# A change to a kernel

A Trainium2 kernel in raw Bass. Each change is traced through the code before it is run; then its result is given, and at the end why.

## The inputs

From the reference program:

~~~python
D_MODEL = 1024
BATCH = 1
SEQ = 1024
DEPTH = 1
DEC_BATCH = 1
DEC_SEQ = 32
PAST_LEN = 512
CHUNK = 64
D_LRU = 1024
N_LRU_BLOCKS = 8
LRU_BLOCK = D_LRU // N_LRU_BLOCKS
CONV_WIDTH = 4
LRU_C = 8.0
N_RET_HEADS = 8
RET_QK_DIM = 128
RET_V_DIM = 128
D_RET_QK = N_RET_HEADS * RET_QK_DIM
D_RET_V = N_RET_HEADS * RET_V_DIM
ROPE_BASE = 10000.0
N_GROUPS = 4
EXPERTS_PER_GROUP = 8
N_EXPERTS = N_GROUPS * EXPERTS_PER_GROUP
TOP_K = 2
D_EXPERT = 512
MOE_BLOCK = 128
EPS = 1e-6
IN_WIDTHS = (D_LRU, D_LRU, D_RET_QK, D_RET_QK, D_RET_V, D_RET_V, D_MODEL, D_MODEL)
D_IN = sum(IN_WIDTHS)
kernel_name = "hybrid_rglru_retention_hmoe_stream_step"
~~~

The reference program's inputs, by name, type and shape:

~~~text
x_prompt: float32 [1, 1024, 1024]
x_sample: float32 [1, 32, 1024]
cache_conv: float32 [1, 1, 3, 1024]
state_lru: float32 [1, 1, 1024]
state_ret: float32 [1, 1, 8, 128, 128]
norm_mix_g: float32 [1, 1024]
w_in: float32 [1, 1024, 8192]
conv_w: float32 [1, 4, 1024]
conv_b: float32 [1, 1024]
lru_wa: float32 [1, 8, 128, 128]
lru_ba: float32 [1, 1024]
lru_wx: float32 [1, 8, 128, 128]
lru_bx: float32 [1, 1024]
lru_lambda: float32 [1, 1024]
ret_gn_g: float32 [1, 1024]
w_lru_o: float32 [1, 1024, 1024]
w_ret_o: float32 [1, 1024, 1024]
w_out: float32 [1, 1024, 1024]
norm_ffn_g: float32 [1, 1024]
w_router_group: float32 [1, 1024, 4]
b_router_group: float32 [1, 4]
w_router_expert: float32 [1, 1024, 32]
b_router_expert: float32 [1, 32]
w_exp_gate: float32 [1, 32, 1024, 512]
w_exp_up: float32 [1, 32, 1024, 512]
w_exp_down: float32 [1, 32, 512, 1024]
norm_final_g: float32 [1024]
~~~

## The kernel

This version passes the check below. Parts that the changes do not touch are left out, as marked.

~~~python
from contextlib import ExitStack
import numpy as np
import concourse.bass as bass
from concourse import mybir
F32 = mybir.dt.float32
F32R = mybir.dt.float32r
U32 = mybir.dt.uint32
I32 = mybir.dt.int32
ALU = mybir.AluOpType
ACT = mybir.ActivationFunctionType
AX = mybir.AxisListType
ds = bass.ds
P = 128
D = 1024
KD = D // P
SEQ = 1024
DEC = 32
PAST = 512
T = SEQ + DEC
NT = SEQ // P
NTILE = NT + 1
CT = 3
CW = T // CT
CONV = 4
PAD = CONV - 1
XP = PAD + SEQ + PAD + DEC
XC = XP - PAD
S0 = SEQ + PAD
CHUNK = 64
HEADS = 8
GROUPS = 4
PER_GROUP = 8
E = GROUPS * PER_GROUP
FE = 512
KF = FE // P
CHUNK_W = 4 * FE
SLOTS = 96
# ... lines 38 to 45 stand in the diff
TB_SIN = TB_COS + T
TB_MASK = TB_SIN + T
TB_QDEC = TB_MASK + HEADS * P
TB_KDEC = TB_QDEC + HEADS * P
TB_KDECS = TB_KDEC + HEADS
TB_GT = TB_KDECS + HEADS
TB_GS = TB_GT + HEADS
TB_N = TB_GS + HEADS
CN_ID = 0
CN_TRI = CN_ID + P
# ... lines 56 to 60 left out
LOG_TERMS = 9
def shape_tables():
# ... lines 63 to 71 left out
    scale = float(P) ** -0.5
# ... lines 73 to 97 left out
class Steps:
    def __init__(self, eng, sem, base=0):
        self.eng, self.sem, self.base, self.n = eng, sem, base, 0
    def did(self, ins):
        ins.then_inc(self.sem, 1)
        self.n += 1
    def wait(self):
        self.eng.wait_ge(self.sem, self.base + self.n)
    def link(self, ins):
        self.did(ins)
        self.wait()
class Mixer:
    def __init__(self, nc, ctx, R):
        self.nc, self.passed = nc, R.passed
        sb = lambda n, s, d=F32: ctx.enter_context(nc.sbuf_tensor(n, s, d))
        sem = lambda n: R.spend(ctx.enter_context(nc.semaphore(f"job_{n}")))
        self.xn_hi = sb("xn_hi", [P, KD, T], F32R)
        self.xn_lo = sb("xn_lo", [P, KD, T], F32R)
        self.u = R.u[:].rearrange("p (k t) -> p k t", k=KD)
        self.w_raw = [sb(f"w_raw{s}", [P, KD, P]) for s in range(2)]
        self.w_hi = [sb(f"w_hi{s}", [P, KD, P], F32R) for s in range(2)]
# ... lines 119 to 125 stand in the diff
        self.tile_done = [sem(f"tile_done{s}") for s in range(2)]
        self.tile_free = [sem(f"tile_free{s}") for s in range(2)]
    def bank_set(self, ctx, s):
        return [ctx.enter_context(self.nc.psum_tensor(f"job_ps{s}{c}", [P, 512], F32)) for c in range(CT)]
class Jobs:
    def __init__(self, M, before):
        self.M, self.before = M, before
    def load(self, sp, s, turn, src):
        M, turn = self.M, turn + self.before
        if not (isinstance(turn, int) and turn == 0):
            wait_alone(sp, M.split_done[s], turn, M.passed)
        sp.dma_start(M.w_raw[s][:], src.rearrange("(k p) n -> p k n", p=P)).then_inc(M.raw_in[s], 16)
    def split(self, pool, s, turn):
        M, turn = self.M, turn + self.before
        pool.wait_ge(M.raw_in[s], turn * 16 + 16)
        if not (isinstance(turn, int) and turn == 0):
            wait_alone(pool, M.tile_done[s], turn * CT, M.passed)
        pool.tensor_copy(M.w_hi[s][:], M.w_raw[s][:]).then_inc(M.hi_done[s], 1)
        pool.wait_ge(M.hi_done[s], turn + 1)
        pool.tensor_tensor(M.w_lo[s][:], M.w_raw[s][:], M.w_hi[s][:].bitcast(F32),
                           ALU.subtract).then_inc(M.split_done[s], 1)
    def column(self, pe, s, turn, c, x_hi, x_lo, before_k=lambda k: None):
        M, turn = self.M, turn + self.before
        pe.wait_ge(M.split_done[s], turn + 1)
        if not (isinstance(turn, int) and turn == 0):
            pe.wait_ge(M.tile_free[s], turn * CT + (c + 1 - CT))
        cols = slice(c * CW, (c + 1) * CW)
        out = M.psum[s][c][:, 0:CW]
        for k in range(KD):
            before_k(k)
            pe.matmul(out, M.w_hi[s][:, k, :], x_hi[:, k, cols], start=(k == 0), stop=False)
            pe.matmul(out, M.w_hi[s][:, k, :], x_lo[:, k, cols], start=False, stop=False)
            mm = pe.matmul(out, M.w_lo[s][:, k, :], x_hi[:, k, cols], start=False, stop=(k == KD - 1))
        mm.then_inc(M.tile_done[s], 1)
    def product(self, pe, s, turn, x_hi, x_lo, after=lambda c: None):
        for c in range(CT):
            self.column(pe, s, turn, c, x_hi, x_lo)
            after(c)
    def tile_ready(self, eng, s, turn, c):
        eng.wait_ge(self.M.tile_done[s], (turn + self.before) * CT + c + 1)
    def tile_taken(self, eng, s, turn, c):
        eng.wait_ge(self.M.tile_free[s], (turn + self.before) * CT + c + 1)
    def taken(self, eng, s, turn):
        eng.wait_ge(self.M.tile_free[s], (turn + self.before) * CT + CT)
# ... lines 170 to 327 stand in the diff
        sb = lambda n, s, d=F32: ctx.enter_context(nc.sbuf_tensor(n, s, d))
        sem = lambda n: R.spend(keep.enter_context(nc.semaphore(f"lru_{n}")))
        psum = M.psum
        pg = [ctx.enter_context(nc.psum_tensor(f"lru_pg{g}", [P, 512], F32)) for g in range(2)]
        xp = sb("conv_in", [P, XP])
        xc = sb("conv_out", [P, XC])
        wg = sb("w_gates", [P, 2, P])
        r = sb("r_gate", [P, XC])
        tl = sb("tanh_la", [P, XC])
        gl, ig = [None, None], [None, None]
        gl[0], ig[0] = sb("gelu_gate0", [P, T]), sb("i_gate0", [P, XC])
        a = sb("decay_a", [P, XC])
        mu = sb("mult", [P, XC])
        hs = sb("hidden", [P, XC])
        gl[1], ig[1] = sb("gelu_gate1", [P, T]), sb("i_gate1", [P, XC])
        wg_in = sem("wg_in")
        conv_step = sem("conv_step")
        xc_done = sem("xc_done")
        gate_done = sem("gate_done")
        gate_free = [sem(f"gate_free{g}") for g in range(2)]
        a_out = sem("a_out")
        tl_out = sem("tl_out")
        m2_done = sem("m2_done")
        mult_out = sem("mult_out")
        chain = sem("chain")
        u_done = sem("u_done")
        xp_set = sem("xp_set")
        CG = XC // CT
# ... lines 356 to 358 left out
        w_in = A["w_in"][0]
    def sync(sp):
        def gates(n):
            if n:
                sp.wait_ge(gate_done, n * (2 * CT))
            for g, name in enumerate(("lru_wa", "lru_wx")):
                sp.dma_start(wg[:, g, :], A[name][0, n, :, :]).then_inc(wg_in, 16)
        def load(s, n):
            J.load(sp, s, n, w_in[:, n * P + s * D:n * P + s * D + P] if n < KD else following[s])
        gates(0)
        load(0, 1)
        load(1, 1)
        for n in range(1, KD):
            load(0, n + 1)
            gates(n)
            load(1, n + 1)
    def gpsimd(pool):
        for n in range(1, KD + 1):
            for s in range(2):
                J.split(pool, s, n)
    def tensor(pe):
        def gates(n, c):
            if c == 0:
                pe.wait_ge(wg_in, n * 32 + 32)
                pe.wait_ge(xc_done, n + 1)
            for g in range(2):
                if n or c:
                    pe.wait_ge(gate_free[g], n * CT + c)
# ... lines 387 to 393 stand in the diff
            gates(LAST, c)
        J.product(pe, 0, KD, M.xn_hi, M.xn_lo)
    def scalar(act):
        def conv_input(n):
            if n:
                act.wait_ge(conv_step, n * CONV_STEPS)
            act.activation(xp[:, PAD + SEQ:PAD + SEQ + PAD],
                           R.par[:, PR_CACHE:PR_CACHE + 24].rearrange("p (j n) -> p j n", n=KD)[:, :, n], ACT.Copy)
            for c in range(CT):
                J.tile_ready(act, 0, n, c)
                lo, hi = c * CW, min((c + 1) * CW, SEQ)
                ins = act.activation(xp[:, PAD + lo:PAD + hi], psum[0][c][:, 0:hi - lo], ACT.Copy)
                if hi - lo < CW:
                    ins = act.activation(xp[:, PAD + S0:XP], psum[0][c][:, hi - lo:CW], ACT.Copy)
# ... lines 408 to 415 left out
        def sigmoids(n):
            for c in range(CT):
                for g, (dst, bias) in enumerate(((r, PR_BA), (ig[n % 2], PR_BX))):
                    act.wait_ge(gate_done, n * (2 * CT) + 2 * c + g + 1)
                    act.activation(dst[:, c * CG:(c + 1) * CG], pg[g][:, 0:CG], ACT.Sigmoid,
                                   bias=R.par[:, n + bias:n + bias + 1]).then_inc(gate_free[g], 1)
        def decay(n):
            act.wait_ge(gate_free[0], n * CT + CT)
            if n:
                act.wait_ge(u_done, n)
            act.activation(a[:], r[:], ACT.Exp, scale=R.lam_neg[:, n:n + 1]).then_inc(a_out, 1)
            act.activation(tl[:], r[:], ACT.Tanh, scale=R.lam_pos[:, n:n + 1]).then_inc(tl_out, 1)
# ... lines 428 to 430 left out
        for n in range(KD):
# ... lines 432 to 436 left out
            act.activation(mu[:], mu[:], ACT.Sqrt).then_inc(mult_out, 1)
            if n < LAST:
                gelu(n + 1)
    def vector(dve):
        stage = R.stage[:].rearrange("p (j n) -> p j n", n=KD)
        def conv(n):
            st = Steps(dve, conv_step, n * CONV_STEPS)
            J.taken(dve, 0, n)
            if n:
                dve.wait_ge(gate_done, n * (2 * CT))
# ... lines 447 to 458 left out
        def mult(n):
# ... lines 460 to 463 left out
            dve.wait_ge(gate_free[1], n * CT + CT)
# ... lines 465 to 467 left out
            dve.scalar_tensor_tensor(out=mu[:], in0=mu[:], scalar=1.0, in1=tl[:],
                                     op0=ALU.add, op1=ALU.mult).then_inc(m2_done, 1)
        def scan(n):
# ... lines 471 to 483 left out
            dve.tensor_tensor(M.u[:, n, SEQ:T], gl[n % 2][:, SEQ:T], hs[:, S0:XC], ALU.mult).then_inc(u_done, 1)
# ... lines 485 to 504 left out
def merge(nc, keep, A, R, J, tag, gate_col, w_out_name, src, dst, following, before, pe_between=lambda pe, c: None,
          entry=None):
    M = J.M
    with ExitStack() as ctx:
        sb = lambda n, s, d=F32: ctx.enter_context(nc.sbuf_tensor(f"{tag}_{n}", s, d))
        sem = lambda n: R.spend(keep.enter_context(nc.semaphore(f"{tag}_{n}")))
        psum = M.psum
# ... lines 512 to 527 left out
    def sync(sp):
# ... lines 529 to 535 left out
        def load_old(j):
            if src is not None:
                sp.dma_start(old[:], src[j]).then_inc(old_in, 16)
# ... lines 539 to 544 left out
        for j in range(KD):
            load_gate(j + 3) if j + 3 <= KD + 1 else None
            load_out(j + 2) if j + 2 < KD else None
            if j == KD - 2 and not following:
                sp.wait_ge(u_split, KD)
                for k in range(KD):
                    sp.dma_start(R.u[:, k * D:(k + 1) * D], A["w_out"][0][k * P:(k + 1) * P, :]).then_inc(R.w_out_in, 16)
            sp.wait_ge(m_done, j * CT + CT)
# ... lines 553 to 555 left out
    def gpsimd(pool):
        for j in range(KD):
            J.split(pool, *out_at(j))
            if j + 2 < KD:
                J.split(pool, *gate_at(j + 2))
            elif following:
                J.split(pool, 1, j + 1)
    def tensor(pe):
        def split_of(k):
            pe.wait_ge(u_split, k + 1)
        J.product(pe, *gate_at(1), M.xn_hi, M.xn_lo, lambda c: pe_between(pe, c))
        for j in range(KD):
            J.column(pe, *out_at(j), 0, u_hi, u_lo, before_k=split_of if j == 0 else lambda k: None)
            for c in range(1, CT):
                J.column(pe, *out_at(j), c, u_hi, u_lo)
            if j + 2 < KD:
                J.product(pe, *gate_at(j + 2), M.xn_hi, M.xn_lo)
            elif following and j + 2 == KD:
                J.product(pe, 1, KD - 1, M.xn_hi, M.xn_lo)
    def scalar(act):
        def sigmoid(j):
            if j >= 2:
                act.wait_ge(m_stored[j % 2], 16 * (j // 2))
            s, turn = gate_at(j)
            for c in range(CT):
                J.tile_ready(act, s, turn, c)
                act.activation(sg[j % 2][:, c * CW:(c + 1) * CW], psum[s][c][:, 0:CW],
                               ACT.Sigmoid).then_inc(M.tile_free[s], 1)
        sigmoid(0)
        before.after_first_gate(act)
        for k in range(KD):
            before.u_hi_free(act, k)
            act.activation(u_hi[:, k, :], M.u[:, k, :], ACT.Copy).then_inc(u_hi_done, 1)
        for j in range(1, KD):
            sigmoid(j)
# ... lines 591 to 596 left out
    def vector(dve):
        u_lo_part(dve, before.late_k)
        for j in range(KD):
            m = sg[j % 2]
            s, turn = out_at(j)
            for c in range(CT):
                cols = slice(c * CW, (c + 1) * CW)
# ... lines 604 to 617 left out
class Turns:
# ... lines 619 to 622 left out
    def __init__(self, nc, ctx, keep, R):
        self.passed = R.passed
        self.bank = [ctx.enter_context(nc.psum_tensor(f"ret_turn{b}", [P, 4, P], F32)) for b in range(2)]
        self.free = [R.spend(keep.enter_context(nc.semaphore(f"ret_turn_free{b}"))) for b in range(2)]
        self.done = {s: R.spend(keep.enter_context(nc.semaphore(f"ret_{s}_done"))) for s in ("sc", "o", "vt", "ot", "kt", "kv")}
    def at(self, kind, h, stage, c):
# ... lines 629 to 634 left out
        before = sum(bank_of[p] == bank for p in mine[:mine.index((stage, c))])
# ... lines 636 to 640 left out
        b, before = self.at(kind, h, stage, c)
# ... lines 642 to 644 left out
    def ready(self, eng, kind, h, head, stage, c):
        wait_alone(eng, self.done[stage], head * 3 + c + 1, self.passed)
        b, _ = self.at(kind, h, stage, c)
        return self.bank[b], self.free[b]
    def taken(self, eng, kind, h, stage, c):
        b, before = self.at(kind, h, stage, c)
# ... lines 651 to 653 left out
def retention(nc, keep, A, R, J, out_prompt, out_sample, following, earlier):
    M = J.M
    with ExitStack() as ctx:
        sb = lambda n, s, d=F32: ctx.enter_context(nc.sbuf_tensor(f"ret_{n}", s, d))
        sem = lambda n: R.spend(keep.enter_context(nc.semaphore(f"ret_{n}")))
        psum = M.psum
# ... lines 660 to 664 left out
        tb = sb("tables", [P, TB_N])
        state = sb("states", [P, NTILE, P])
        pt = sb("scores", [P, NTILE, P])
# ... lines 668 to 671 left out
        on = sb("out_tokens", [P, NTILE, P])
# ... lines 673 to 689 left out
        w_in = A["w_in"][0]
        STATE_STEPS = NT + 1
        STATS_STEPS = 2 * NTILE + 1
        ROPE_STEPS = 7
        cols = lambda t: slice(t * P, (t + 1) * P) if t < NT else slice(SEQ, T)
        rows = lambda t: P if t < NT else DEC
# ... lines 696 to 726 left out
    def gpsimd(pool):
        with pool.Fori(0, HEADS) as h:
            for n in range(2, 6):
                J.split(pool, n % 2, h * 2 + n // 2)
# ... lines 731 to 825 left out
    def deviation(act, head):
        act.wait_ge(centred, (head + 1) * NTILE)
        act.activation(sd[:], mv[:, :, 1:2].rearrange("p t o -> p (t o)"), ACT.Sqrt,
                       bias=R.eps[:]).then_inc(sd_out, 1)
    def scalar(act):
        def take(s, turn, dst, func, after=lambda c: None):
# ... lines 832 to 999 left out
EARLY, LATE = slice(0, 6), slice(6, NTILE)
class Router:
    def __init__(self, nc, ctx, R, H):
        sb = lambda n, s, d=F32: ctx.enter_context(nc.sbuf_tensor(f"rt_{n}", s, d))
        sem = lambda n: ctx.enter_context(nc.semaphore(f"rt_{n}"))
# ... lines 1005 to 1022 left out
        before = sb("before", [P, NTILE + 1, E])
# ... lines 1024 to 1031 left out
        ones = sb("ones", [1, E])
# ... lines 1033 to 1038 left out
        g_in = sem("g_in")
# ... lines 1040 to 1051 left out
        st = Steps(None, step)
# ... lines 1053 to 1113 left out
        def vector(dve):
            choose(dve, LATE)
            place(dve, LATE)
            weigh_gates(dve, st)
            dve.wait_ge(slots_turned, 1)
            st.did(dve.tensor_scalar(slot_none[:], self.pm, 0.5, NOWHERE, ALU.is_lt, ALU.mult))
            st.link(dve.tensor_copy(slot_f[:], self.pm))
            st.link(dve.scalar_tensor_tensor(out=slot_f[:], in0=slot_f[:], scalar=-1.0, in1=slot_none[:],
                                             op0=ALU.add, op1=ALU.add))
            dve.tensor_copy(H.slots[:], slot_f[:]).then_inc(self.slots_done, 1)
            self.steps = st
# ... lines 1125 to 1156 left out
        def scalar(act):
            act.wait_ge(st_turned, 1)
            act.activation(H.small[:], pst, ACT.Copy).then_inc(self.st_out, 1)
            act.wait_ge(g_in, 2)
            act.activation(g_exp[:], g_exp[:], ACT.Exp).then_inc(exp_out, 1)
            act.wait_ge(d_in, 2)
            act.activation(ratio[:], ratio[:], ACT.Exp).then_inc(exp_out, 1)
# ... lines 1164 to 1188 left out
        def tensor(pe):
            pe.transpose(pst, R.stage[:], R.ident[:]).then_inc(st_turned, 1)
            pe.wait_ge(self.st_out, 1)
            pe.wait_ge(in_slot_done, 2)
            for k in range(2):
                slots_of(pe, EARLY, k)
            pe.wait_ge(took_done, 2)
            n = LATE.start * E
            pe.matmul(pr[:, n:], R.const[:, CN_ONE:CN_ONE + P],
                      before[:, LATE.start:NTILE + 1].rearrange("p t e -> p (t e)"), start=True, stop=False)
            pe.matmul(pr[:, n:NTILE * E], R.const[:, CN_TRI:CN_TRI + P], took[:, LATE].rearrange("p t e -> p (t e)"),
                      start=False, stop=True).then_inc(rank_done, 1)
            for k in range(2):
                pe.wait_ge(in_slot_done, 3 + k)
                mm = slots_of(pe, LATE, k)
            mm.then_inc(slots_turned, 1)
# ... lines 1205 to 1210 left out
def out_proj(nc, A, R, H, router, merged, xf_rows, h_rows):
    with ExitStack() as ctx:
        sb = lambda n, s, d=F32: ctx.enter_context(nc.sbuf_tensor(f"op_{n}", s, d))
        sem = lambda n: ctx.enter_context(nc.semaphore(f"op_{n}"))
        ps = lambda n, s: ctx.enter_context(nc.psum_tensor(f"op_{n}", s, F32))
        XR = H.XR
        w_raw = [R.u[:, k * D:(k + 1) * D] for k in range(KD)]
        w_hi = sb("w_hi", [P, KD, D], F32R)
        w_lo = sb("w_lo", [P, KD, D], F32R)
# ... lines 1220 to 1226 left out
        ss, rms, rstd = (sb(n, [P, NTILE]) for n in ("sum_sq", "rms", "rstd"))
        g_ffn = sb("g_ffn", [P, D])
        po = [ps(f"out{n}", [P, 512]) for n in range(2)]
        pt = [ps(f"turned{n}", [P, 4, P]) for n in range(2)]
# ... lines 1231 to 1234 left out
        x_in = [sem(f"x_in{b}") for b in range(XR)]
# ... lines 1236 to 1239 left out
        sq_done, rms_done = sem("sq_done"), sem("rms_done")
        rstd_done = sem("rstd_done")
        xf_done = sem("xf_done")
        turned = sem("turned")
# ... lines 1244 to 1248 left out
        rows = lambda t: P if t < NT else DEC
# ... lines 1250 to 1352 left out
                def split(t):
                    b, n = t % 2, rows(t)
                    act.wait_ge(m_in[b], 16 * (t // 2) + 16)
                    if t >= 2:
                        act.wait_ge(out_done[1], t - 1)
                    act.activation(m_hi[b][:, :, 0:n], m_raw[b][:, :, 0:n], ACT.Copy).then_inc(m_hi_done, 1)
# ... lines 1359 to 1390 left out
                def split(t):
                    b, n = t % 2, rows(t)
                    dve.wait_ge(m_hi_done, t + 1)
                    dve.tensor_tensor(m_lo[b][:, :, 0:n], m_raw[b][:, :, 0:n], m_hi[b][:, :, 0:n].bitcast(F32),
                                      ALU.subtract).then_inc(m_lo_done, 1)
# ... lines 1396 to 1429 left out
class Chunks:
    RAW = 8
    SPLIT = 3
# ... lines 1433 to 1438 left out
def experts(nc, A, R, H, router, xf_rows, h_rows, outs):
    with ExitStack() as ctx:
        sb = lambda n, s, d=F32: ctx.enter_context(nc.sbuf_tensor(f"ex_{n}", s, d))
        sem = lambda n: ctx.enter_context(nc.semaphore(f"ex_{n}"))
        ps = lambda n, s: ctx.enter_context(nc.psum_tensor(f"ex_{n}", s, F32))
        SPLIT, RAW, AT, N_CHUNKS = Chunks.SPLIT, Chunks.RAW, Chunks.AT, len(Chunks.ORDER)
        y_prompt, y_sample, conv_p, lru_p, conv_s, lru_s = outs
        w_hi = [sb(f"w_hi{c}", [P, CHUNK_W], F32R) for c in range(SPLIT)]
        w_lo = [sb(f"w_lo{c}", [P, CHUNK_W], F32R) for c in range(SPLIT)]
# ... lines 1448 to 1456 left out
        py = [ps(f"y{m}", [P, 512]) for m in range(2)]
        slot_ident = R.ident[0:SLOTS, 0:SLOTS]
        hi_done, lo_done, used = sem("hi_done"), sem("lo_done"), sem("used")
# ... lines 1460 to 1475 left out
        ov_w_in, ov_x_in = osem("w_in"), osem("x_in")
# ... lines 1477 to 1481 left out
        fsem = lambda n: ctx.enter_context(nc.semaphore(f"fi_{n}"))
        fin = [R.u[:, t * D:(t + 1) * D] for t in range(NT)] + [H.more[:, 0:D]]
        warm = sb("fi_warm", [1, 1])
        junk, g_fin = sb("fi_square", [P, D]), sb("fi_g", [P, D])
        ss, rms, rstd = (sb(f"fi_{n}", [P, NTILE]) for n in ("sum_sq", "rms", "rstd"))
        h_in = [fsem(f"h_in{t}") for t in range(NTILE)]
        g_in, st_stored, out_stored = fsem("g_in"), fsem("st_stored"), fsem("out_stored")
        sq_done, rms_done, rstd_done, out_done = fsem("sq_done"), fsem("rms_done"), fsem("rstd_done"), fsem("out_done")
        n_rows = lambda t: P if t < NT else DEC
# ... lines 1491 to 1508 left out
        with nc.Block() as block:
            @block.sync
            def _(sp):
# ... lines 1512 to 1524 left out
                def each(i):
                    e = listed(sp, i)
                    sp.wait_ge(ov_weighed, i * (2 * NTILE) + 2)
                    for dst, name in ((ov_wg, "w_exp_gate"), (ov_wu, "w_exp_up"), (ov_wd, "w_exp_down")):
                        src = A[name][0, ds(e, 1)].rearrange("o (k p) n -> p (o k) n", p=P)
# ... lines 1530 to 1548 left out
            def _(pool):
# ... lines 1550 to 1553 left out
                def load(e):
                    b = e % XE
                    if e >= XE:
                        pool.wait_ge(x_turned, 2 * (e - XE) + 2)
                        rows_of(e)
                    pool.wait_ge(row_set, e + 1)
                    pool.indirect_dma_start(
                        out=xe[b][0:SLOTS, :], out_offset=None, in_=xf_rows,
                        in_offset=bass.IndirectOffsetOnAxis(ap=row[e % ROWS][:], axis=0),
                        bounds_check=T - 1, oob_is_err=False).then_inc(xe_in[b], 16)
# ... lines 1564 to 1598 left out
            def _(pe):
# ... lines 1600 to 1611 left out
                def up_or_gate(e, out, cs):
                    for i, c in enumerate(cs):
                        n = AT[e, c]
                        pe.wait_ge(lo_done, n + 1)
                        hi = w_hi[n % SPLIT][:].rearrange("p (k n) -> p k n", k=4)
                        lo = w_lo[n % SPLIT][:].rearrange("p (k n) -> p k n", k=4)
# ... lines 1618 to 1628 left out
                def down(e):
                    pe.wait_ge(h_lo_done, e + 1)
                    pe.wait_ge(y_done, N2 * e)
                    for i, c in enumerate((4, 5)):
                        n = AT[e, c]
                        pe.wait_ge(lo_done, n + 1)
                        hi = w_hi[n % SPLIT][:].rearrange("p (k n) -> p k n", k=2)
                        lo = w_lo[n % SPLIT][:].rearrange("p (k n) -> p k n", k=2)
                        for k in range(2):
                            kk = 2 * i + k
                            for m in range(N2):
                                at = slice(m * 512, m * 512 + 512)
# ... lines 1641 to 1643 left out
                def down_last(e):
                    pe.wait_ge(h_lo_done, e + 1)
                    for m, out in enumerate((pg, pu)):
                        at = slice(m * 512, m * 512 + 512)
                        for i, c in enumerate((4, 5)):
                            n = AT[e, c]
                            pe.wait_ge(lo_done, n + 1)
                            hi = w_hi[n % SPLIT][:].rearrange("p (k n) -> p k n", k=2)
                            lo = w_lo[n % SPLIT][:].rearrange("p (k n) -> p k n", k=2)
# ... lines 1653 to 1709 left out
            def _(act):
                def hi(e, c):
                    n = AT[e, c]
                    act.wait_ge(H.raw_in[n % RAW], 16 * (n // RAW) + 16)
                    if n >= SPLIT:
                        act.wait_ge(used, n - SPLIT + 1)
                    act.activation(w_hi[n % SPLIT][:], H.raw[n % RAW], ACT.Copy).then_inc(hi_done, 1)
# ... lines 1717 to 1727 left out
                def out_half(e, m, src):
                    act.activation(y[e % 2][0:SLOTS, m * 512:m * 512 + 512], src[0:SLOTS, :], ACT.Copy,
                                   scale=H.w_slot[:, e:e + 1]).then_inc(y_done, 1)
# ... lines 1731 to 1765 left out
                def each(i):
                    def body(t, g, n):
                        act.wait_ge(ov_gu_done, g * 2)
                        for m in range(2):
                            act.wait_ge(ov_x_turned, g * 2 + m + 1)
                            act.activation(ov_x_t[:, 4 * m:4 * m + 4, 0:n], px[m][:, :, 0:n], ACT.Copy).then_inc(ov_x_out, 1)
# ... lines 1772 to 1776 left out
                        act.activation(ov_hid_t[:, :, 0:n], ph[:, :, 0:n], ACT.Copy).then_inc(ov_h_out, 1)
# ... lines 1778 to 1781 left out
                for i, t in enumerate(LAST_FIRST):
                    n = n_rows(t)
                    act.wait_ge(h_in[t], 16)
                    act.activation(junk[0:n, :], fin[t][0:n, :], ACT.Square,
                                   accum_out=ss[0:n, t:t + 1]).then_inc(sq_done, 1)
                    act.wait_ge(sq_done, i + 1)
                    act.activation(rms[0:n, t:t + 1], ss[0:n, t:t + 1], ACT.Sqrt, bias=R.eps[0:n, :],
                                   scale=1.0 / D).then_inc(rms_done, 1)
            @block.vector
            def _(dve):
                def lo(e, c):
                    n = AT[e, c]
                    dve.wait_ge(hi_done, n + 1)
                    dve.tensor_tensor(w_lo[n % SPLIT][:], H.raw[n % RAW], w_hi[n % SPLIT][:].bitcast(F32),
                                      ALU.subtract).then_inc(lo_done, 1)
                def x_part(e):
                    for m in range(2):
                        dve.wait_ge(x_hi_done, 2 * e + m + 1)
                        dve.tensor_tensor(x_lo[:, 4 * m:4 * m + 4, :], px[m][:, :, 0:SLOTS],
                                          x_hi[:, 4 * m:4 * m + 4, :].bitcast(F32), ALU.subtract).then_inc(x_lo_done, 1)
                def h_part(e):
                    dve.wait_ge(h_hi_done, e + 1)
                    dve.tensor_tensor(h_lo[:], ph[:, :, 0:SLOTS], h_hi[:].bitcast(F32), ALU.subtract).then_inc(h_lo_done, 1)
# ... lines 1805 to 1854 left out
                dve.wait_ge(g_in, 16)
                for i, t in enumerate(LAST_FIRST):
                    n = n_rows(t)
                    dve.wait_ge(rms_done, i + 1)
                    dve.reciprocal(rstd[0:n, t:t + 1], rms[0:n, t:t + 1]).then_inc(rstd_done, 1)
                    dve.wait_ge(rstd_done, i + 1)
                    dve.scalar_tensor_tensor(out=fin[t][0:n, :], in0=fin[t][0:n, :], scalar=rstd[0:n, t:t + 1],
                                             in1=g_fin[0:n, :], op0=ALU.mult, op1=ALU.mult).then_inc(out_done, 1)
class Resident:
    def __init__(self, nc, ctx):
        sb = lambda n, s, d=F32: ctx.enter_context(nc.sbuf_tensor(n, s, d))
        self.passed = ctx.enter_context(nc.semaphore("passed"))
        self.spent = []
        self.const = sb("const", [P, CN_N])
        self.ident = self.const[:, CN_ID:CN_ID + P]
        self.par = sb("par", [P, PR_N])
        self.stage = sb("stage", [P, ST_N])
        self.eps = sb("eps", [P, 1])
        self.u = sb("u", [P, KD * T])
        self.w_out_in = ctx.enter_context(nc.semaphore("w_out_in"))
        self.lam_neg = sb("lam_neg", [P, 8])
        self.lam_pos = sb("lam_pos", [P, 8])
    def spend(self, sem):
        self.spent.append(sem)
        return sem
class Routed:
    def __init__(self, nc, ctx, R):
        sb = lambda n, s, d=F32: ctx.enter_context(nc.sbuf_tensor(f"h_{n}", s, d))
        self.more = sb("raw_more", [P, 4 * CHUNK_W])
        self.raw = [x[:, c * CHUNK_W:(c + 1) * CHUNK_W] for x in (R.u, self.more) for c in range(4)]
        self.raw_in = [ctx.enter_context(nc.semaphore(f"raw_in{c}")) for c in range(Chunks.RAW)]
        self.XR = 3
        self.h_stored = [ctx.enter_context(nc.semaphore(f"h_stored{b}")) for b in range(self.XR)]
        self.xf_stored = [ctx.enter_context(nc.semaphore(f"xf_stored{b}")) for b in range(2)]
# ... lines 1889 to 1891 left out
        self.bias = sb("bias", [P, ROUT])
        self.slots = sb("slots", [SLOTS, E], U32)
        self.w_slot = sb("w_slot", [SLOTS, E])
        self.small = sb("small", [ST_N, P])
        self.w_over = sb("w_over", [P, NTILE, E])
        self.over = sb("over", [1, E + 1], I32)
def trunk_kernel(nc, A, outs):
    y_prompt, y_sample, conv_p, lru_p, ret_p, conv_s, lru_s, ret_s = outs
    merged_lru = nc.dram_tensor("merged_lru", (KD, P, T), F32).ap()
    merged = nc.dram_tensor("merged", (KD, P, T), F32).ap()
    h_rows = nc.dram_tensor("h_rows", (T, D), F32).ap()
    xf_rows = nc.dram_tensor("xf_rows", (T, D), F32).ap()
    with ExitStack() as ctx:
        R = Resident(nc, ctx)
# ... lines 1906 to 1913 stand in the diff
            rt = retention(nc, mixer, A, R, Jobs(M, 2 * KD), ret_p[0, 0], ret_s[0, 0],
                           (block("w_in", 7), A["w_in"][0][:, 7 * D + P:7 * D + 2 * P]), ml)
# ... lines 1916 to 1922 stand in the diff
                    for stage in stages:
                        stage.sync(sp)
                    rt.all_stored(sp)
                    mr.all_stored(sp)
                @program.gpsimd
                def _(pool):
                    for stage in stages:
                        stage.gpsimd(pool)
                @program.tensor
                def _(pe):
                    for stage in stages:
                        stage.tensor(pe)
                @program.scalar
                def _(act):
                    for stage in stages:
                        stage.scalar(act)
                @program.vector
                def _(dve):
                    for stage in stages:
                        stage.vector(dve)
        H = Routed(nc, ctx, R)
# ... lines 1944 to 1946 left out
_INS = ["x_prompt", "x_sample", "cache_conv", "state_lru", "state_ret", "norm_mix_g", "w_in", "conv_w", "conv_b",
        "lru_wa", "lru_ba", "lru_wx", "lru_bx", "lru_lambda", "ret_gn_g", "w_lru_o", "w_ret_o", "w_out", "norm_ffn_g",
        "w_router_group", "b_router_group", "w_router_expert", "b_router_expert", "w_exp_gate", "w_exp_up",
        "w_exp_down", "norm_final_g"]
_OUTS = [(1, SEQ, D), (1, DEC, D), (1, 1, PAD, D), (1, 1, D), (1, 1, HEADS, P, P),
         (1, 1, PAD, D), (1, 1, D), (1, 1, HEADS, P, P)]
def kernel(**inputs):
    import numpy as _np
    import concourse.bacc as _bacc
    from concourse.bass_utils import run_bass_kernel_spmd as _run
    nc = _bacc.Bacc("TRN2", target_bir_lowering=False, num_devices=1)
    arrays, A = {}, {}
    tables, small = shape_tables()
# ... lines 1960 to 1966 stand in the diff
    outs = [nc.dram_tensor(f"out_{i}", shape, F32, kind="ExternalOutput").ap() for i, shape in enumerate(_OUTS)]
    trunk_kernel(nc, A, outs)
    r = _run(nc, [arrays], core_ids=[0])
    return tuple(r.results[0][f"out_{i}"] for i in range(len(_OUTS)))
~~~

## The check

Each version is built for the chip and then run in the instruction-level simulator with its race detector on. The run must end, and the outputs must be finite and agree with the reference within bounds. A version can fail by a data race, a semaphore race, a deadlock, NaN or inf, wrong values, a read of memory that it has not written, or a refusal by the build. The simulator fills memory that was never written with NaN and refuses most reads of bytes that still belong to an earlier tile.

## Change 1, to the kernel above

~~~diff
--- before.py
+++ after.py
@@ -38,8 +38,10 @@
 ROUT = GROUPS + E
 EPS = 1e-6
 BIG = 3.0e38
-PR_GFFN, PR_CONVW, PR_CONVB, PR_BA, PR_BX, PR_LAM, PR_GN, PR_LRU, PR_CACHE = 0, 8, 40, 48, 56, 64, 72, 80, 88
-PR_N = 112
+PR_VECTORS = ("norm_ffn_g", "conv_w", "conv_b", "lru_ba", "lru_bx", "lru_lambda", "ret_gn_g", "state_lru", "cache_conv",
+              "norm_mix_g")
+PR_GFFN, PR_CONVW, PR_CONVB, PR_BA, PR_BX, PR_LAM, PR_GN, PR_LRU, PR_CACHE, PR_GMIX = 0, 8, 40, 48, 56, 64, 72, 80, 88, 112
+PR_N = 120
 ST_CONVP, ST_CONVS, ST_LRUP, ST_LRUS = 0, 24, 48, 56
 ST_N = 64
 TB_COS = 0
@@ -119,7 +121,7 @@
         self.w_lo = [sb(f"w_lo{s}", [P, KD, P], F32R) for s in range(2)]
         self.gate = [sb(f"gate{b}", [P, T]) for b in range(2)]
         self.spare = sb("spare", [P, T])
-        self.psum = [self.bank_set(ctx, 0)]
+        self.psum = [self.bank_set(ctx, s) for s in range(2)]
         self.raw_in = [sem(f"raw_in{s}") for s in range(2)]
         self.hi_done = [sem(f"hi_done{s}") for s in range(2)]
         self.split_done = [sem(f"split_done{s}") for s in range(2)]
@@ -170,158 +172,142 @@
 class Programs:
     def __init__(self, sync, gpsimd, tensor, scalar, vector):
         self.sync, self.gpsimd, self.tensor, self.scalar, self.vector = sync, gpsimd, tensor, scalar, vector
-def normalise(nc, A, R, J, following):
+def normalise(nc, keep, A, R, J, following):
     M = J.M
-    RING = 4
+    HALVES = (slice(0, 4), slice(4, KD))
     with ExitStack() as ctx:
-        sb = lambda n, s, d=F32: ctx.enter_context(nc.sbuf_tensor(n, s, d))
-        sem = lambda n: R.spend(ctx.enter_context(nc.semaphore(n)))
-        xt = [sb(f"x_tile{b}", [P, D]) for b in range(RING)]
-        g_mix = sb("g_mix", [P, D])
-        junk = sb("square", [P, D])
-        ss, rms, rstd = (sb(n, [P, NTILE]) for n in ("sum_sq", "rms", "rstd"))
-        rows = sb("par_rows", [PR_N, P])
-        sp_e = sb("sp_e", [P, 8])
-        sp_s = sb("sp_s", [P, 8])
-        sp_q = sb("sp_q", [P, 8])
-        sp_a = sb("sp_a", [P, 8])
-        pt = [[ctx.enter_context(nc.psum_tensor(f"pt{b}{n}", [P, 4, P], F32)) for n in range(2)] for b in range(2)]
-        pp = ctx.enter_context(nc.psum_tensor("pp", [P, 512], F32))
-        par_in = sem("par_in")
-        const_in = sem("const_in")
-        par_t = sem("par_t")
-        par_done = sem("par_done")
-        eps_done = sem("eps_done")
-        g_in = sem("g_in")
-        x_in = [sem(f"x_in{b}") for b in range(RING)]
-        sq_done, rms_done, rstd_done = sem("sq_done"), sem("rms_done"), sem("rstd_done")
-        scaled = sem("scaled")
-        turned = sem("turned")
-        hi_done, lo_done = sem("xn_hi_done"), sem("xn_lo_done")
-        exp_done = sem("exp_done")
-        abs_done = sem("abs_done")
-        dve_step = sem("dve_step")
-        n_rows = lambda t: P if t < NT else DEC
-        cols = lambda t: slice(t * P, t * P + n_rows(t))
-        with nc.Block() as block:
-            @block.sync
-            def _(sp):
-                def load(t):
-                    b = t % RING
-                    if t >= RING:
-                        sp.wait_ge(turned, 2 * (t - RING + 1))
-                    src = A["x_prompt"][0, cols(t), :] if t < NT else A["x_sample"][0]
-                    sp.dma_start(xt[b][0:n_rows(t), :], src).then_inc(x_in[b], 16)
-                load(0)
-                sp.dma_start(R.const[:], A["const_small"]).then_inc(const_in, 16)
-                load(1)
-                sp.dma_start(g_mix[:], A["norm_mix_g"][0].partition_broadcast(P)).then_inc(g_in, 16)
-                for t in range(2, RING):
-                    load(t)
-                vectors = [(PR_GFFN, "norm_ffn_g"), (PR_CONVW, "conv_w"), (PR_CONVB, "conv_b"), (PR_BA, "lru_ba"),
-                           (PR_BX, "lru_bx"), (PR_LAM, "lru_lambda"), (PR_GN, "ret_gn_g"), (PR_LRU, "state_lru"),
-                           (PR_CACHE, "cache_conv")]
-                for at, name in vectors:
-                    src = A[name]
-                    src = src[0, 0] if name == "cache_conv" else src[0]
-                    src = (src.rearrange("j (n p) -> (j n) p", p=P) if name in ("conv_w", "cache_conv")
-                           else src.rearrange("o (n p) -> (o n) p", p=P) if name == "state_lru"
-                           else src.rearrange("(n p) -> n p", p=P))
-                    sp.dma_start(rows[at:at + src.shape[0], :], src).then_inc(par_in, 16)
-                for s_ in range(2):
-                    J.load(sp, s_, 0, following[s_])
-                for t in range(NTILE):
-                    if t >= RING:
-                        load(t)
-            @block.scalar
-            def _(act):
-                act.wait_ge(eps_done, 1)
-                def hi(t):
-                    for m in range(2):
-                        act.wait_ge(turned, 2 * t + m + 1)
-                        act.activation(M.xn_hi[:, 4 * m:4 * m + 4, cols(t)], pt[t % 2][m][:, :, 0:n_rows(t)],
-                                       ACT.Copy).then_inc(hi_done, 1)
-                for t in range(NTILE):
-                    b, n = t % RING, n_rows(t)
-                    act.wait_ge(x_in[b], 16 * (t // RING) + 16)
-                    act.activation(junk[0:n, :], xt[b][0:n, :], ACT.Square,
-                                   accum_out=ss[0:n, t:t + 1]).then_inc(sq_done, 1)
-                    act.wait_ge(sq_done, t + 1)
-                    act.activation(rms[0:n, t:t + 1], ss[0:n, t:t + 1], ACT.Sqrt, bias=R.eps[0:n, :],
-                                   scale=1.0 / D).then_inc(rms_done, 1)
-                    if t:
-                        hi(t - 1)
-                hi(NT)
-                act.wait_ge(abs_done, 1)
-                act.activation(sp_e[:], sp_a[:], ACT.Exp, scale=-1.0).then_inc(exp_done, 1)
-            @block.vector
-            def _(dve):
-                dve.memset(R.eps[:], EPS).then_inc(eps_done, 1)
-                dve.memset(R.stage[:], 0.0)
-                dve.wait_ge(g_in, 16)
-                def lo(t):
-                    for m in range(2):
-                        dve.wait_ge(hi_done, 2 * t + m + 1)
-                        at = M.xn_hi[:, 4 * m:4 * m + 4, cols(t)]
-                        dve.tensor_tensor(M.xn_lo[:, 4 * m:4 * m + 4, cols(t)], pt[t % 2][m][:, :, 0:n_rows(t)],
-                                          at.bitcast(F32), ALU.subtract).then_inc(lo_done, 1)
-                for t in range(NTILE):
-                    b, n = t % RING, n_rows(t)
-                    dve.wait_ge(rms_done, t + 1)
-                    dve.reciprocal(rstd[0:n, t:t + 1], rms[0:n, t:t + 1]).then_inc(rstd_done, 1)
-                    dve.wait_ge(rstd_done, t + 1)
-                    dve.scalar_tensor_tensor(out=xt[b][0:n, :], in0=xt[b][0:n, :], scalar=rstd[0:n, t:t + 1],
-                                             in1=g_mix[0:n, :], op0=ALU.mult, op1=ALU.mult).then_inc(scaled, 1)
-                    if t:
-                        lo(t - 1)
-                lo(NT)
-                dve.wait_ge(par_t, 1)
-                dve.tensor_copy(R.par[:], pp[:, 0:PR_N]).then_inc(par_done, 1)
-                dve.wait_ge(par_done, 1)
-                st = Steps(dve, dve_step)
-                lam = R.par[:, PR_LAM:PR_LAM + 8]
-                st.link(dve.tensor_scalar(sp_s[:], lam, -1.0, None, ALU.mult))
-                dve.tensor_tensor(sp_a[:], sp_s[:], lam, ALU.max).then_inc(abs_done, 1)
-                dve.wait_ge(exp_done, 1)
-                st.link(dve.tensor_scalar(sp_q[:], sp_e[:], 2.0, None, ALU.add))
-                st.link(dve.reciprocal(sp_q[:], sp_q[:]))
-                st.link(dve.tensor_tensor(sp_e[:], sp_e[:], sp_q[:], ALU.mult))
-                st.link(dve.tensor_tensor(sp_q[:], sp_e[:], sp_e[:], ALU.mult))
-                st.link(dve.memset(sp_a[:], 1.0 / (2 * LOG_TERMS - 1)))
-                for j in range(LOG_TERMS - 2, -1, -1):
-                    st.link(dve.tensor_tensor(sp_a[:], sp_a[:], sp_q[:], ALU.mult))
-                    st.link(dve.tensor_scalar(sp_a[:], sp_a[:], 1.0 / (2 * j + 1), None, ALU.add))
-                st.link(dve.tensor_tensor(sp_a[:], sp_a[:], sp_e[:], ALU.mult))
-                st.link(dve.tensor_scalar(sp_s[:], sp_s[:], 0.0, None, ALU.max))
-                st.link(dve.scalar_tensor_tensor(out=sp_s[:], in0=sp_a[:], scalar=2.0, in1=sp_s[:],
-                                                 op0=ALU.mult, op1=ALU.add))
-                dve.tensor_scalar(R.lam_neg[:], sp_s[:], -8.0, None, ALU.mult)
-                dve.tensor_scalar(R.lam_pos[:], sp_s[:], 8.0, None, ALU.mult)
-            @block.tensor
-            def _(pe):
-                pe.wait_ge(const_in, 16)
-                for t in range(NTILE):
-                    b, n = t % RING, n_rows(t)
-                    pe.wait_ge(scaled, t + 1)
-                    for m in range(2):
-                        if t >= 2:
-                            pe.wait_ge(lo_done, 2 * (t - 2) + m + 1)
-                        for k in range(4):
-                            ins = pe.transpose(pt[t % 2][m][:, k, 0:n], xt[b][0:n, (4 * m + k) * P:(4 * m + k + 1) * P],
-                                               R.ident[0:n, 0:n])
-                        ins.then_inc(turned, 1)
-                    for c in range(CT):
-                        last = ((c + 1) * CW - 1) // P
-                        if t == min(last + 2, NT):
-                            pe.wait_ge(lo_done, 2 * last + 2)
-                            J.column(pe, 0, 0, c, M.xn_hi, M.xn_lo)
-                    if t == RING:
-                        pe.wait_ge(par_in, 16 * 9)
-                        pe.transpose(pp[:, 0:PR_N], rows[:], R.ident[0:PR_N, 0:PR_N]).then_inc(par_t, 1)
-            @block.gpsimd
-            def _(pool):
-                for s_ in range(2):
-                    J.split(pool, s_, 0)
+        sb = lambda n, s, d=F32: ctx.enter_context(nc.sbuf_tensor(f"nm_{n}", s, d))
+        sem = lambda n: R.spend(keep.enter_context(nc.semaphore(f"nm_{n}")))
+        x = R.u[:].rearrange("p (c k t) -> p c k t", c=CT, k=KD)
+        sq = [sb(f"square{b}", [P, KD, CW]) for b in range(2)]
+        rms = [sb(f"rms{b}", [P, CW]) for b in range(2)]
+        ones = sb("ones", [P, 4 * P])
+        warm = sb("warm", [P, 1])
+        sp_e, sp_s, sp_q, sp_a = (sb(n, [P, 8]) for n in ("sp_e", "sp_s", "sp_q", "sp_a"))
+        total = [ctx.enter_context(nc.psum_tensor(f"nm_total{b}", [P, 512], F32)) for b in range(2)]
+        par_in, const_in = sem("par_in"), sem("const_in")
+        x_in = [[sem(f"x_in{c}{m}") for m in range(2)] for c in range(CT)]
+        set_done = sem("set_done")
+        sq_done, summed = sem("sq_done"), sem("summed")
+        rms_done, xn_done = sem("rms_done"), sem("xn_done")
+        hi_done, lo_done = sem("hi_done"), sem("lo_done")
+        abs_done, exp_done = sem("abs_done"), sem("exp_done")
+        lam_done, dve_step = sem("lam_done"), sem("dve_step")
+        cols = lambda c: slice(c * CW, (c + 1) * CW)
+    def sync(sp):
+        def load(c):
+            for m, ks in enumerate(HALVES):
+                sp.dma_start(x[:, c, ks, :], A["x_columns"][c][:, ks, :]).then_inc(x_in[c][m], 16)
+        sp.dma_start(R.par[:], A["par_columns"]).then_inc(par_in, 16)
+        load(0)
+        for s in range(2):
+            J.load(sp, s, 0, following[s])
+        load(1)
+        load(2)
+        sp.dma_start(R.const[:], A["const_small"]).then_inc(const_in, 16)
+    def gpsimd(pool):
+        pass
+    def tensor(pe):
+        def sums(c):
+            if c == 2:
+                pe.wait_ge(rms_done, 1)
+            for k in range(KD):
+                if k % 4 == 0:
+                    pe.wait_ge(sq_done, 2 * c + k // 4 + 1)
+                mm = pe.matmul(total[c % 2][:, 0:CW], ones[:, 0:P], sq[c % 2][:, k, :], start=(k == 0), stop=(k == KD - 1))
+            mm.then_inc(summed, 1)
+        def column(s, c):
+            J.column(pe, s, 0, c, M.xn_hi, M.xn_lo,
+                     before_k=lambda k: pe.wait_ge(lo_done, 2 * c + k // 4 + 1) if k % 4 == 0 else None)
+        pe.wait_ge(set_done, 1)
+        for _ in range(3):
+            pe.matmul(total[1][:], ones[:, 0:P], ones[:], start=True, stop=True)
+        sums(0)
+        sums(1)
+        for c in range(CT):
+            for s in range(2):
+                column(s, c)
+            if c == 0:
+                sums(2)
+        pe.wait_ge(const_in, 16)
+    def scalar(act):
+        def square(c):
+            if c == 2:
+                act.wait_ge(summed, 1)
+            for m, ks in enumerate(HALVES):
+                act.wait_ge(x_in[c][m], 16)
+                act.activation(sq[c % 2][:, ks, :], x[:, c, ks, :], ACT.Square).then_inc(sq_done, 1)
+        def root(c):
+            act.wait_ge(summed, c + 1)
+            if c == 2:
+                act.wait_ge(xn_done, 2)
+            act.activation(rms[c % 2][:], total[c % 2][:, 0:CW], ACT.Sqrt, bias=R.eps[:], scale=1.0 / D).then_inc(rms_done, 1)
+        def hi(c):
+            for m, ks in enumerate(HALVES):
+                act.wait_ge(xn_done, 2 * c + m + 1)
+                act.activation(M.xn_hi[:, ks, cols(c)], x[:, c, ks, :], ACT.Copy).then_inc(hi_done, 1)
+        act.wait_ge(set_done, 2)
+        act.activation(warm[:], R.eps[:], ACT.Exp)
+        act.wait_ge(abs_done, 1)
+        act.activation(sp_e[:], sp_a[:], ACT.Exp, scale=-1.0).then_inc(exp_done, 1)
+        square(0)
+        act.activation(warm[:], R.eps[:], ACT.Sqrt)
+        for s in range(2):
+            act.wait_ge(M.raw_in[s], 16)
+            act.activation(M.w_hi[s][:], M.w_raw[s][:], ACT.Copy).then_inc(M.hi_done[s], 1)
+        root(0)
+        square(1)
+        hi(0)
+        root(1)
+        square(2)
+        hi(1)
+        root(2)
+        hi(2)
+        act.wait_ge(par_in, 16)
+        act.wait_ge(lam_done, 2)
+    def vector(dve):
+        dve.memset(ones[:], 1.0).then_inc(set_done, 1)
+        dve.memset(R.eps[:], EPS).then_inc(set_done, 1)
+        dve.memset(R.stage[:], 0.0)
+        dve.wait_ge(par_in, 16)
+        st = Steps(dve, dve_step)
+        lam = R.par[:, PR_LAM:PR_LAM + 8]
+        st.link(dve.tensor_scalar(sp_s[:], lam, -1.0, None, ALU.mult))
+        dve.tensor_tensor(sp_a[:], sp_s[:], lam, ALU.max).then_inc(abs_done, 1)
+        dve.wait_ge(exp_done, 1)
+        st.link(dve.tensor_scalar(sp_q[:], sp_e[:], 2.0, None, ALU.add))
+        st.link(dve.reciprocal(sp_q[:], sp_q[:]))
+        st.link(dve.tensor_tensor(sp_e[:], sp_e[:], sp_q[:], ALU.mult))
+        st.link(dve.tensor_tensor(sp_q[:], sp_e[:], sp_e[:], ALU.mult))
+        st.link(dve.memset(sp_a[:], 1.0 / (2 * LOG_TERMS - 1)))
+        for j in range(LOG_TERMS - 2, -1, -1):
+            st.link(dve.tensor_tensor(sp_a[:], sp_a[:], sp_q[:], ALU.mult))
+            st.link(dve.tensor_scalar(sp_a[:], sp_a[:], 1.0 / (2 * j + 1), None, ALU.add))
+        st.link(dve.tensor_tensor(sp_a[:], sp_a[:], sp_e[:], ALU.mult))
+        st.link(dve.tensor_scalar(sp_s[:], sp_s[:], 0.0, None, ALU.max))
+        st.link(dve.scalar_tensor_tensor(out=sp_s[:], in0=sp_a[:], scalar=2.0, in1=sp_s[:],
+                                         op0=ALU.mult, op1=ALU.add))
+        dve.tensor_scalar(R.lam_neg[:], sp_s[:], -8.0, None, ALU.mult).then_inc(lam_done, 1)
+        dve.tensor_scalar(R.lam_pos[:], sp_s[:], 8.0, None, ALU.mult).then_inc(lam_done, 1)
+        for s in range(2):
+            dve.wait_ge(M.hi_done[s], 1)
+            dve.tensor_tensor(M.w_lo[s][:], M.w_raw[s][:], M.w_hi[s][:].bitcast(F32),
+                              ALU.subtract).then_inc(M.split_done[s], 1)
+        for c in range(CT):
+            r = rms[c % 2]
+            dve.wait_ge(rms_done, c + 1)
+            st.link(dve.reciprocal(r[:], r[:]))
+            for k in range(KD):
+                ins = dve.scalar_tensor_tensor(out=x[:, c, k, :], in0=x[:, c, k, :],
+                                               scalar=R.par[:, PR_GMIX + k:PR_GMIX + k + 1], in1=r[:],
+                                               op0=ALU.mult, op1=ALU.mult)
+                if k % 4 == 3:
+                    ins.then_inc(xn_done, 1)
+            for m, ks in enumerate(HALVES):
+                dve.wait_ge(hi_done, 2 * c + m + 1)
+                dve.tensor_tensor(M.xn_lo[:, ks, cols(c)], x[:, c, ks, :], M.xn_hi[:, ks, cols(c)].bitcast(F32),
+                                  ALU.subtract).then_inc(lo_done, 1)
+    return Programs(sync, gpsimd, tensor, scalar, vector)
 def lru(nc, keep, A, R, J, following):
     M = J.M
     with ExitStack() as ctx:
@@ -387,7 +373,8 @@
                 pe.matmul(pg[g][:, 0:CG], wg[:, g, :], xc[:, c * CG:(c + 1) * CG],
                           start=True, stop=True).then_inc(gate_done, 1)
         for n in range(KD):
-            J.product(pe, 1, n, M.xn_hi, M.xn_lo)
+            if n:
+                J.product(pe, 1, n, M.xn_hi, M.xn_lo)
             if n < LAST:
                 J.product(pe, 0, n + 1, M.xn_hi, M.xn_lo, lambda c: gates(n, c))
         for c in range(CT):
@@ -1906,8 +1893,7 @@
         with ExitStack() as mixer:
             M = Mixer(nc, mixer, R)
             block = lambda name, col=0: A[name][0][:, col * D:col * D + P]
-            normalise(nc, A, R, Jobs(M, 0), (block("w_in", 0), block("w_in", 1)))
-            M.psum.append(M.bank_set(mixer, 1))
+            nm = normalise(nc, mixer, A, R, Jobs(M, 0), (block("w_in", 0), block("w_in", 1)))
             ru = lru(nc, mixer, A, R, Jobs(M, 0), (block("w_in", 6), A["w_in"][0][:, 6 * D + P:6 * D + 2 * P]))
             ml = merge(nc, mixer, A, R, Jobs(M, KD), "ml", 6, "w_lru_o", None, merged_lru,
                        (block("w_in", 4), block("w_in", 3)), ru)
@@ -1916,7 +1902,7 @@
             mr = merge(nc, mixer, A, R, Jobs(M, 2 * KD + 2 * HEADS), "mr", 7, "w_ret_o", merged_lru, merged, None, rt,
                        rt.last_turned, rt.spare_free)
             rt.next_split = mr.u_lo_part
-            stages = (ru, ml, rt, mr)
+            stages = (nm, ru, ml, rt, mr)
             with nc.Block() as program:
                 @program.sync
                 def _(sp):
@@ -1960,7 +1946,11 @@
     chunked = lambda name: _np.asarray(inputs[name])[0].reshape(E, 2, CHUNK_W * P // inputs[name].shape[-1] // P, P, -1) \
         .transpose(0, 1, 3, 2, 4).reshape(E, 2, P, CHUNK_W)
     chunks = _np.concatenate([chunked(n) for n in ("w_exp_gate", "w_exp_up", "w_exp_down")], 1)
-    for name, a in [(n, inputs[n]) for n in _INS] + [("w_chunks", chunks), ("const_tables", tables), ("const_small", small)]:
+    par = _np.concatenate([_np.asarray(inputs[n]).reshape(-1, P) for n in PR_VECTORS], 0).T
+    columns = _np.concatenate([_np.asarray(inputs[n])[0] for n in ("x_prompt", "x_sample")], 0) \
+        .reshape(CT, CW, KD, P).transpose(0, 3, 2, 1)
+    for name, a in [(n, inputs[n]) for n in _INS] + [("w_chunks", chunks), ("par_columns", par), ("x_columns", columns),
+                                                     ("const_tables", tables), ("const_small", small)]:
         a = _np.ascontiguousarray(a)
         arrays[f"in_{name}"] = a
         A[name] = nc.dram_tensor(f"in_{name}", a.shape, mybir.dt.from_np(a.dtype), kind="ExternalInput").ap()
~~~

### Trace

1. Hunks in order.
 - Constants: `PR_N` goes from 112 to 120, with `PR_GMIX` at 112.
 - Mixer: both PSUM sets are allocated at once.
 - `normalise`: rewritten from its own Block into a `Programs` stage. It uses `nm_square0/1`, `nm_rms0/1`, `ones`, `warm`, `sp_*`, two `nm_total` banks, and x in `R.u`.
 - `lru.tensor`: the turn-0 product of set 1 is skipped.
 - `trunk_kernel`: `nm` joins `stages`, and the late bank-set append goes.
 - Host: adds `par_columns` and `x_columns`.

2. Shapes. The parameter columns are 8+32+8+8+8+8+8+8+24+8 = 120, matching the offsets. x_columns is 1056 rows reshaped to (3, 352, 8, 128) and transposed to (3, 128, 8, 352). `A["x_columns"][c][:, ks, :]` is then [128, 4, 352], the same as `x[:, c, ks, :]`. `R.u` holds 8*1056 = 8448 = 3*8*352 elements. These agree.

3. PSUM. Six banks for M.psum plus two `nm_total` make 8. On leaving the `with`, `nm_total` is freed and `lru_pg0/1` take those banks. The first write to pg waits on `xc_done` 1. Vector raises it after its nm work, which waited `rms_done` 3, so both totals have been read. This alias is ordered.

4. Sums. sums(0) waits `sq_done` 1 and 2 and writes total[0]. sums(1) waits 3 and 4 and writes total[1], behind three warm matmuls on the same engine. sums(2) reuses total[0] after `rms_done` 1 and waits 5 and 6. square(2) reuses sq[0] after `summed` 1. root(2) overwrites rms[0] after `xn_done` 2, which is the end of c=0's scaling on VectorE. Those reuses are guarded.

5. Is there a cycle?
 - Scalar needs `abs_done`, which needs only par, then squares, then the weight hi copies.
 - Vector's weight lo waits `hi_done[s]` 1, then `rms_done` 1.
 - hi(0) waits `xn_done` 1 and 2, which Vector raises before waiting on hi.
 - PE column c=0 waits `lo_done` 1 and 2, and sums(2) follows. root(2) waits `summed` 3.
 - Vector reaches c=2 only after lo of c=1, whose hi(1) precedes root(2).
 No wait closes a loop.

6. Weight splits. Scalar raises `hi_done[s]` to 1 and Vector raises `split_done[s]` to 1. lru's Pool starts at n=1: it waits `raw_in` 32 and `tile_done` 3, then `hi_done` 2. Its load waits `split_done` 1. The counters continue correctly. The skipped product(1, 0) is supplied by nm's `column(1, c)`, so `tile_done[1]` reaches 3.

7. SBUF lifetimes. `normalise` opens `with ExitStack() as ctx` and leaves it before its programs are emitted, so lru allocates over the same bytes. Previously the nc.Block of normalise had ended before lru's Block began; now both stages run as one program per engine, and only semaphores separate them.
 Offsets per partition from the common base, nm side: square0 is 8*352*4 = 11264 bytes, 0 to 11264; square1 runs to 22528; rms0 to 23936; rms1 to 25344; ones to 27392.
 lru side: `conv_in` is 1062*4 = 4248; `conv_out` 4236, to 8484; `w_gates` 1024, 8484 to 9508; r to 13744; tl to 17980; gelu_gate0 to 22204; i_gate0 to 26440; decay_a beyond. Small padding does not change the picture.

8. `conv_in` over square0: Vector writes xp only after its wait for `rms_done` 3, and Scalar only after its own nm program, where root(2) waited `summed` 3, so PE had finished reading sq. `gelu_gate0` over square1 is covered by the same wait. `conv_out`, written by Vector, follows `rms_done` 3 and so `summed` 3. `i_gate0` over rms and ones is written after `gate_done`, which lies behind `xc_done` and Vector's nm work. Those are ordered.

9. What holds back the write of `w_gates`, over square0 bytes 8484 to 9508 (row k=6 of sq[0], which starts at 8448)? Its writer is a DMA from the sync program. nm.sync issues par, load(0), two `J.load` calls at turn 0 (`if not (isinstance(turn, int) and turn == 0)` skips their wait), load(1), load(2) and const. It contains no wait. Next comes lru.sync's `gates(0)`: `if n:` is false, so `sp.dma_start(wg[:, g, :], A[name][0, n, :, :]).then_inc(wg_in, 16)` is issued at once. The first wait on SP is in the following `load(0, 1)`.
 The other side is `act.activation(sq[c % 2][:, ks, :], x[:, c, ks, :], ACT.Square)` for c=0 and c=2, m=1, and PE's read `sq[c % 2][:, k, :]` at k=6.

10. Could anything order them indirectly? ACT waits on x_in, a different DMA's semaphore; `wg_in` is waited for only by PE in gates(n, c), long after. The Trainium skill's DMA page says two DMAs through one engine are not ordered, and that completion is not FIFO per issuing engine. Even a FIFO would not help here, because square(2) comes after load(2) lands, with `wg` queued just behind const. Nothing orders the wg write against Square's write or the PE read. If Square(2) lands last, lru also multiplies by squares instead of gate weights.

11. Remaining places. lru's u writes into `R.u` come after Vector's last read of x, and `hi_done` 6 covers Scalar's reads. `R.const` is first needed after PE's `const_in` wait. `R.par` for Scalar is covered by `par_in`. The bodies of conv and gelu are partly left out, and the finding does not depend on them.

12. The forecast is a data race on SBUF: the unguarded `w_gates` DMA against `nm_square0`. It exists on every schedule, since no semaphore path joins the two, and is met before any wrong value reaches an output.

Verdict before the run: it fails with a data race (chance of passing: 6 in 100).

### Result

The version failed with a data race.

~~~text
RaceCondition: Single-core race (core 0)
WRITE(nm_square0) without proper synchronization with prior op WRITE(w_gates) that updates lru_wg_in to 16, but this WRITE only waited on lru_wg_in >= 0. The prior op is SDMA packets on HWDGE queue of SP (qSPDynamicHW) engines 0,1,2,3,4,5,6,7,8,9,10,11,12,13,14,15 (#10 on engine 0).
Prior Instruction I-62 :  SP DMACopy out=[dt.float32@w_gates_set:[[256, 128], [1, 128]]] in=[dt.float32@in_lru_wa_set:[[128, 128], [1, 128]]] queue=qSPDynamicHW mode=Copy oob_is_err=True cce_op=AluOpType.bypass single_packet=False ant_dge_precooked=True  update:S[lru_wg_in]+=16
Current Instruction I-5538 : ACT Activation wait:S[nm_x_in01]>=16 out=[dt.float32@nm_square0_set+1408:[[2816, 128], [1, 1408]]] in=[dt.float32@u_set+1408:[[8448, 128], [1, 1408]], 0, 1, 0] func=ActivationFunctionType.Square  update:S[nm_sq_done]++1
~~~

## Why change 1 failed

Another version passed the same check. Against the failing version:

~~~diff
--- before.py
+++ after.py
@@ -182,7 +182,7 @@
         sq = [sb(f"square{b}", [P, KD, CW]) for b in range(2)]
         rms = [sb(f"rms{b}", [P, CW]) for b in range(2)]
         ones = sb("ones", [P, 4 * P])
-        warm = sb("warm", [P, 1])
+        warm = sb("warm", [P, 2])
         sp_e, sp_s, sp_q, sp_a = (sb(n, [P, 8]) for n in ("sp_e", "sp_s", "sp_q", "sp_a"))
         total = [ctx.enter_context(nc.psum_tensor(f"nm_total{b}", [P, 512], F32)) for b in range(2)]
         par_in, const_in = sem("par_in"), sem("const_in")
@@ -247,11 +247,11 @@
                 act.wait_ge(xn_done, 2 * c + m + 1)
                 act.activation(M.xn_hi[:, ks, cols(c)], x[:, c, ks, :], ACT.Copy).then_inc(hi_done, 1)
         act.wait_ge(set_done, 2)
-        act.activation(warm[:], R.eps[:], ACT.Exp)
+        act.activation(warm[:, 0:1], R.eps[:], ACT.Exp)
         act.wait_ge(abs_done, 1)
         act.activation(sp_e[:], sp_a[:], ACT.Exp, scale=-1.0).then_inc(exp_done, 1)
         square(0)
-        act.activation(warm[:], R.eps[:], ACT.Sqrt)
+        act.activation(warm[:, 1:2], R.eps[:], ACT.Sqrt)
         for s in range(2):
             act.wait_ge(M.raw_in[s], 16)
             act.activation(M.w_hi[s][:], M.w_raw[s][:], ACT.Copy).then_inc(M.hi_done[s], 1)
@@ -317,7 +317,6 @@
         pg = [ctx.enter_context(nc.psum_tensor(f"lru_pg{g}", [P, 512], F32)) for g in range(2)]
         xp = sb("conv_in", [P, XP])
         xc = sb("conv_out", [P, XC])
-        wg = sb("w_gates", [P, 2, P])
         r = sb("r_gate", [P, XC])
         tl = sb("tanh_la", [P, XC])
         gl, ig = [None, None], [None, None]
@@ -326,6 +325,7 @@
         mu = sb("mult", [P, XC])
         hs = sb("hidden", [P, XC])
         gl[1], ig[1] = sb("gelu_gate1", [P, T]), sb("i_gate1", [P, XC])
+        wg = sb("w_gates", [P, 2, P])
         wg_in = sem("wg_in")
         conv_step = sem("conv_step")
         xc_done = sem("xc_done")
~~~

`normalise` leaves its `with ExitStack() as ctx` before any program is emitted, so lru's buffers take the same SBUF bytes. In lru, `conv_in` (4248 bytes) and `conv_out` (4236) put `w_gates` at 8484 to 9508, inside row k=6 of `nm_square0` (8448 to 9856).

nm's `sync` has no wait, and lru's `gates(0)` skips its own through `if n:`. The two `wg` DMAs therefore issue straight behind the nm loads. I-62 writes `w_gates`. I-5538, the second half of `square(0)`, waits only on `nm_x_in01` and writes bytes from 5632 on. ScalarE never waits on `lru_wg_in`, hence ">= 0".

The deciding rule is the message's: overlapping writes by a DMA from SP and by ScalarE need a wait between them. The Trainium skill's DMA page adds that only a DMA's full completion count shows its data has landed. In the passing kernel `normalise` ran in its own `nc.Block`, closed before lru's program.

The repair declares `wg` after `i_gate1`, at about 46584 (to 47608), beyond nm's roughly 27528 bytes. This removes the overlap with the nm buffers, a cure. A chip would be harmed: `square(2)` rewrites those bytes much later, likely after the weights landed, and the gate matmul would read squares (not run).

The trace in hindsight. The forecast was right. Steps 7, 9 and 10 decided it: the byte map, the missing wait on SP, and the two unconnected semaphores. Recounted, 8484 to 9508 lies in row k=6, which starts at 6*352*4 = 8448, and the message's offset of 1408 elements is the m=1 half named in step 9. The result settles the doubt of step 9 for c=0; the c=2 write and the PE read of `sq` are not run. Step 11 rests partly on conv and gelu bodies that are left out. The passing version completing the check agrees with the closures of steps 3, 5 and 8 in the simulator. No second fault was named. The passing version also gives the two `warm` activations a column each; the trace did not examine their two writes to the same bytes with no wait between them, and whether the check would have refused them is not run.

To carry over. When a stage with its own Block is merged into one shared program while its buffers are still freed early, compute which later buffers reuse its bytes. For each of them written by a DMA, find a wait on the issuing queue that covers the old accesses, the first trip where `if n:` skips the wait above all.
